# A change to a kernel

A Trainium2 kernel in raw Bass. Each change is traced through the code before it is run; then its result is given, and at the end why.

## The inputs

From the reference program:

~~~python
D_MODEL = 1024
BATCH = 1
SEQ = 256
DEPTH = 2
M_HEADS = 4
M_HEAD_DIM = 128
M_WIDTH = M_HEADS * M_HEAD_DIM
M_CHUNK = 128
CONV_WIDTH = 4
A_HEADS = 8
A_HEAD_DIM = 64
A_WIDTH = A_HEADS * A_HEAD_DIM
MOBA_BLOCK = 256
MOBA_TOPK = 3
Q_CHUNK = 16
REL_BUCKETS = 32
REL_MAX_DIST = 1024
D_FF_DENSE = 2816
N_EXPERTS = 8
TOP_K = 2
D_FF_EXPERT = 3584
N_DENSE = (DEPTH + 1) // 2
N_MOE = DEPTH // 2
EPS = 1e-6
IN_SIZES = (M_WIDTH, M_WIDTH, M_WIDTH, M_WIDTH, M_HEADS, M_HEADS, A_WIDTH, A_WIDTH, A_WIDTH, D_MODEL, D_MODEL)
IN_WIDTH = sum(IN_SIZES)
kernel_name = 'hybrid_mlstm_moba_moe_block'
_drawn_inputs = setup_inputs
def setup_inputs(seed: int = 0) -> dict:
    key = jax.random.key(seed)
    ks = jax.random.split(key, 24)
    f32 = jnp.float32
    def w(k, shape, fan_in):
        return jax.random.normal(k, shape, f32) * (fan_in ** -0.5)
    def gain(k, shape):
        return 1.0 + 0.05 * jax.random.normal(k, shape, f32)
    return {
        'x': jax.random.normal(ks[0], (BATCH, SEQ, D_MODEL), f32),
        'rel_bias': 0.1 * jax.random.normal(ks[1], (REL_BUCKETS, A_HEADS), f32),
        'mix_norm_g': gain(ks[2], (DEPTH, D_MODEL)),
        'w_in': w(ks[3], (DEPTH, D_MODEL, IN_WIDTH), D_MODEL),
        'conv_w': w(ks[4], (DEPTH, CONV_WIDTH, 2 * M_WIDTH), CONV_WIDTH),
        'conv_b': 0.02 * jax.random.normal(ks[5], (DEPTH, 2 * M_WIDTH), f32),
        'igate_b': 0.1 * jax.random.normal(ks[6], (DEPTH, M_HEADS), f32),
        'fgate_b': 3.0 + 3.0 * jax.random.uniform(ks[7], (DEPTH, M_HEADS), f32),
        'mlstm_norm_g': gain(ks[8], (DEPTH, M_WIDTH)),
        'q_norm_g': gain(ks[9], (DEPTH, A_HEAD_DIM)),
        'k_norm_g': gain(ks[10], (DEPTH, A_HEAD_DIM)),
        'w_branch_a': w(ks[11], (DEPTH, M_WIDTH, D_MODEL), M_WIDTH),
        'w_branch_b': w(ks[12], (DEPTH, A_WIDTH, D_MODEL), A_WIDTH),
        'w_out': w(ks[13], (DEPTH, D_MODEL, D_MODEL), D_MODEL),
        'ffn_norm_g': gain(ks[14], (DEPTH, D_MODEL)),
        'dense_w_gate': w(ks[15], (N_DENSE, D_MODEL, D_FF_DENSE), D_MODEL),
        'dense_w_up': w(ks[16], (N_DENSE, D_MODEL, D_FF_DENSE), D_MODEL),
        'dense_w_down': w(ks[17], (N_DENSE, D_FF_DENSE, D_MODEL), D_FF_DENSE),
        'router_w': w(ks[18], (N_MOE, D_MODEL, N_EXPERTS), D_MODEL),
        'expert_w_gate': w(ks[19], (N_MOE, N_EXPERTS, D_MODEL, D_FF_EXPERT), D_MODEL),
        'expert_w_up': w(ks[20], (N_MOE, N_EXPERTS, D_MODEL, D_FF_EXPERT), D_MODEL),
        'expert_w_down': w(ks[21], (N_MOE, N_EXPERTS, D_FF_EXPERT, D_MODEL), D_FF_EXPERT),
    }
def setup_inputs(seed=0):
    import zlib
    import numpy as np
    out = dict(_drawn_inputs(seed))
    spreads = {}
    factors = {'igate_b': 64.0, 'q_norm_g': 4.535, 'k_norm_g': 3.655}
    for name, (base, spread) in spreads.items():
        noise = np.random.default_rng([zlib.crc32(name.encode()), seed]).standard_normal(out[name].shape)
        drawn = base * np.exp(spread * noise) if base else spread * noise
        out[name] = jnp.asarray(drawn.astype(out[name].dtype))
    for name, factor in factors.items():
        out[name] = (out[name] * factor).astype(out[name].dtype)
    return out
~~~

## The kernel

This version passes the check below. Parts that the changes do not touch are left out, as marked.

~~~python
from contextlib import ExitStack
import concourse.bass as bass
from concourse import mybir
F32 = mybir.dt.float32
F32R = mybir.dt.float32r
I32 = mybir.dt.int32
ALU = mybir.AluOpType
ACT = mybir.ActivationFunctionType
AX = mybir.AxisListType.X
P = 128
D = 1024
KT = D // P
S = 256
A = S // P
# ... lines 15 to 20 left out
NE, FE = 8, 3584
# ... lines 22 to 26 left out
PARTS, EXPERT_PARTS = 6, 4
AHEAD, EXPERT_AHEAD = 4, 3
CONV_SPLITS = {1: 11, 3: 12, 5: 13, 6: 14, 7: 15}
COLS = 512
MIX = 60
FFD = FD // COLS * 12 + 6
FFE = FE // COLS * 12
# ... lines 34 to 36 left out
EX0 = 2 * MIX + FFD
SHORT = EX0 - FOUR_PARTS
UNITS = FFE // 2
# ... lines 40 to 51 left out
NARROW = P // 2
# ... lines 53 to 60 left out
R_MIXG, R_FFNG, R_CONVW, R_CONVB, R_MNG, R_QG, R_KG = 0, 16, 32, 96, 112, 120, 122
# ... lines 62 to 67 left out
        for kind, cc in (("gate", c), ("up", c), ("down", c - 1)):
# ... lines 69 to 73 left out
FOUR, TWO, SINGLE = (0, 1, 2, 3), (4, 5), 6
TURNS = 4
RUN = RING // 2
ROW, ROWS = FE, 2 * KT
RUN_ROWS = RUN * UNIT // ROW
NARROW_STEPS = ROWS + 2 * (FE // COLS)
WIDE_ROWS = 7 * ROWS // 2
def job_items(narrow):
    order = [("up" if r % 2 else "gate", r // 2) if narrow else ("up" if r // KT else "gate", r % KT) for r in range(ROWS)]
    rows = [(unit, r // RUN_ROWS // 2, r // RUN_ROWS % 2, r % RUN_ROWS, r % RUN_ROWS * ROW, ROW)
# ... lines 84 to 93 left out
    for kind in ("gate", "up"):
# ... lines 95 to 115 left out
DENSE_W = [COLS] * (FD // COLS) + [FD % COLS]
EXPERT_W = [COLS] * (FE // COLS)
def program(nc, x_in, rel_bias, mix_norm_g, w_in, conv_w, conv_b, igate_b, fgate_b, mlstm_norm_g,
            q_norm_g, k_norm_g, w_branch_a, w_branch_b, w_out, ffn_norm_g, dense_gate, dense_up, dense_down,
            router_w, expert_gate, expert_up, expert_down, consts, bucket_hot, bucket_mask, bias_rows, out):
    with ExitStack() as ctx:
        def sb(name, shape, dt=F32):
            return ctx.enter_context(nc.sbuf_tensor(name, shape, dt))
        def sem(name):
            return ctx.enter_context(nc.semaphore(name))
# ... lines 126 to 141 left out
        vec = sb("vec", [P, P])
# ... lines 143 to 147 left out
        pick = sb("pick", [P, A, P])
# ... lines 149 to 167 left out
        def mb(name, shape, dt=F32):
            return mix.enter_context(nc.sbuf_tensor(name, shape, dt))
# ... lines 170 to 179 left out
        def fb(name, shape, dt=F32):
            return ffn.enter_context(nc.sbuf_tensor(name, shape, dt))
# ... lines 182 to 188 left out
        def eb(name, shape, dt=F32):
            return moe.enter_context(nc.sbuf_tensor(name, shape, dt))
# ... lines 191 to 199 left out
        y_lo = once_of.enter_context(nc.sbuf_tensor("y_lo", [P, COLS], F32R))
# ... lines 201 to 204 left out
        y_hi = eb("y_hi", [P, D], F32R)
# ... lines 206 to 211 left out
        spread = eb("spread", [P, 2, A, P], F32R)
# ... lines 213 to 215 left out
        x_narrow = eb("x_narrow", [P, KT, NARROW])
# ... lines 217 to 219 left out
        wide_lo = jT_lo[:].rearrange("p k t -> p (k t)")
        junk_rows, xn_v = gb[:], xn[:]
# ... lines 222 to 246 left out
        pA = ctx.enter_context(nc.psum_tensor("pA", [P, 4, 512], F32))
        pB = ctx.enter_context(nc.psum_tensor("pB", [P, 4, 512], F32))
# ... lines 249 to 255 left out
        def bank_as(bank, *dims):
            n = 1
            for d in dims:
                n *= d
            names = "abc"[:len(dims)]
            kw_ = {c: d for c, d in zip(names, dims)}
            return bank[:, 0:n].rearrange(f"p ({' '.join(names)}) -> p {' '.join(names)}", **kw_)
        B0, B1, B2, B3 = [pA[:, i, :] for i in range(4)]
        B4, B5, B6, B7 = [pB[:, i, :] for i in range(4)]
# ... lines 265 to 418 left out
        first_at = {unit: u for u, unit in enumerate(first_units())}
        assert len(first_at) == UNITS
        @block.sync
        def _(sp):
# ... lines 423 to 425 left out
            rows = [(R_FFNG, ffn_norm_g.rearrange("l (k p) -> (l k) p", p=P)),
# ... lines 427 to 485 left out
            def once_free(g, use):
# ... lines 487 to 495 left out
                elif name == "parts":
                    sp.wait_ge(s["w_used"], EX0 - EXPERT_PARTS + 2 * (k % 2) + 2)
                elif name == "ga":
                    sp.wait_ge(s["logit_psum"], 1)
            def part_free(j, at_pass, run, at, size):
                owner, before = (j, at_pass - 1) if at_pass else (j - 1, UNITS // RING - 1)
                places = range(at // UNIT, -(-(at + size) // UNIT))
                if owner == 0:
                    sp.wait_ge(s["n_used"], max(first_of_ring[len(ring_of_first) - RING + RUN * run + q] for q in places) + 1)
                elif not is_narrow(owner):
# ... lines 506 to 510 left out
                    sp.wait_ge(s["w_lo_done"], EX0 + FFE * wide_before(owner) + last + 1)
                else:
# ... lines 513 to 516 left out
                    sp.wait_ge(s["n_used"], UNITS + NARROW_STEPS * (narrow_before(owner) - 1) + last + 1)
            def slot_free(u):
                if ring_of_first[u] < RING:
                    first_free(*RING_SLOTS[ring_of_first[u]])
                else:
                    sp.wait_ge(s["n_used"], first_of_ring[ring_of_first[u] - RING] + 1)
            first_order = first_units()
            def expert(e, j, part=None):
                gate, up, down = [w[0][bass.ds(e, 1)] for w in (expert_gate, expert_up, expert_down)]
                gate, up = [w.rearrange("e (k p) n -> p (e k) n", p=P) for w in (gate, up)]
# ... lines 527 to 594 left out
            for a in range(A):
                for half in range(2):
                    sp.wait_ge(s["summed" if half else "last_added"], a + 1)
                    cols = slice(512 * half, 512 * (half + 1))
                    sp.dma_start(out[0, P * a:P * (a + 1), cols], x[:, a, cols]).then_inc(s["stored"], 16)
# ... lines 600 to 627 left out
        PAIR = P + NARROW
# ... lines 629 to 643 left out
        def _(pe):
            mm = nc.tensor.matmul
            def piece(m, work, j=0, between=None, block0=None):
                pe.wait_ge(s["w_lo_done"], piece_count(m, j))
                hi, lo = halves_slot(m)
                for g, (o, (lh, ll), cols, first, swap) in enumerate(work):
                    if between and g == between[0]:
                        between[1]()
                    for n, (l, r) in enumerate(((lh, hi), (lh, lo), (ll, hi))):
                        r = r[:, cols[0]:cols[1]]
                        ins = mm(o, r if swap else l, l if swap else r, start=first and n == 0, stop=True,
                                 skip_group_check=True)
# ... lines 656 to 678 left out
            mm(B3[:, R_MIXG:R_FFNG], vec_rows[R_MIXG:R_FFNG, :], ident[R_MIXG:R_FFNG, R_MIXG:R_FFNG],
               is_transpose=True, start=True, stop=True, skip_group_check=True).then_inc(s["vec_psum"], 1)
# ... lines 681 to 695 left out
            def narrow(q, wq):
                pe.wait_ge(s["wg_lo_done"], wq)
                for k in range(KT):
                    pe.wait_ge(s["hT_lo_done"], 4 * q + k // 2 + 1)
                    mm(B5[0:16, 0:S], wg[:, k, :], hT_hi[:, k, :], start=(k == 0), stop=True, skip_group_check=True)
                    ins = mm(B5[0:8, 0:S], wg_hi[:, k, :], hT_lo[:, k, :], start=False, stop=True,
                             skip_group_check=True)
# ... lines 703 to 711 left out
            def mixer(layer):
                m0 = M0[layer]
                def chunks(a, b):
                    for t in range(a, b):
                        i, q = t // 4, t % 4
                        banks = [pA[:, 2 * (i % 2) + n, :] for n in range(2)]
# ... lines 718 to 743 left out
                if layer == 0:
# ... lines 745 to 748 left out
                    mm(B6[0:AH, 0:BT], rb_sb, hot_sb, start=True, stop=True).then_inc(s["brow_psum"], 1)
                pe.wait_ge(s["lf_ready"], layer + 1)
                mm(B5[:, 0:8], block_of(TRIU), LF, start=True, stop=True).then_inc(s["cum_psum"], 1)
# ... lines 752 to 762 left out
                mm(B7[:, 0:8], block_of(LAST), ST0, start=True, stop=True).then_inc(s["mulast_psum"], 1)
# ... lines 764 to 818 left out
                def logits(pair):
# ... lines 820 to 823 left out
                    for i in range(2):
                        lanes = slice(AD * i, AD * (i + 1))
                        mm(pB[:, i, 0:P], qaT[lanes, pair, 0:P], kaT[lanes, pair, 0:P], start=True, stop=True,
                           skip_group_check=True)
                    for i in range(2):
                        lanes = slice(AD * i, AD * (i + 1))
                        mm(pB[:, i, P:P + S], qaT[lanes, pair, P:S], kaT[lanes, pair, :], start=False, stop=True,
                           skip_group_check=True).then_inc(s["lg_psum"], 1)
# ... lines 832 to 839 left out
                def weigh(pair):
# ... lines 841 to 844 left out
                    for n, (a, lo, hi) in enumerate(((0, 0, S), (1, P, S))):
                        for i in range(2):
                            h = 2 * pair + i
                            ins = mm(B7[AD * i:AD * (i + 1), c0 + lo:c0 + hi], av[:, a, AD * h:AD * (h + 1)],
                                     PT[i][:, S * n:S * n + hi - lo], start=(pair % 2 == 0 and n == 0), stop=True,
                                     skip_group_check=True)
# ... lines 851 to 863 left out
                def turn_block(half, a):
                    pe.wait_ge(s["x_ready"], 8 + 2 * half + a + 1)
                    for i in range(4):
                        k = 4 * half + i
                        bank, c = (B4, i - 2) if (half, a) == (1, 1) and i >= 2 else (pA[:, 2 * (1 - half) + a, :], i)
# ... lines 869 to 939 left out
            for kind, c, at, n in dense_order:
                if kind == "gate" and c:
                    pe.wait_ge(s["silu_done"], c)
# ... lines 943 to 949 left out
                for q in range(n):
# ... lines 951 to 962 left out
                    else:
                        if kind == "gate" and c == 0:
                            pe.wait_ge(s["hT_lo_done"], 4 + q + 1)
                        banks = [pA[:, (0 if kind == "gate" else 2) + a, :] for a in range(A)]
                        chunk_piece(m, q, DENSE_W[c], banks, gT_hi, gT_lo, A)
# ... lines 968 to 983 left out
            def keep_busy(n):
                for i in range(n):
                    mm(B0, ident, cst[:, 0:4, :], start=True, stop=True)
# ... lines 987 to 989 left out
            mm(B7[:, 0:16], block_of(STRICT), sel_v, start=True, stop=True, skip_group_check=True)
            mm(B7[:, 8:24], block_of(ONES), sel[:, 0:1, :].broadcast_to([P, 2, NE]), start=False, stop=True,
               skip_group_check=True)
            mm(B7[:, 16:24], block_of(ONES), sel[:, 1, :], start=False, stop=True, skip_group_check=True)\
                .then_inc(s["rank_psum"], 1)
            NCX = len(EXPERT_W)
            D0 = len(DENSE_W)
            T0 = 2 * D0
            def gather_pair(n):
                pe.wait_ge(s["pick_ready"], n + 2)
                for b in range(4):
                    for h in range(2):
                        for a in range(A):
# ... lines 1003 to 1010 stand in the diff
                        for a in range(A):
# ... lines 1012 to 1030 stand in the diff
                if a or half:
# ... lines 1032 to 1039 stand in the diff
                for part in range(2):
                    if part:
                        pe.wait_ge(s["y_lo_done"], 2 * n + 2)
                    for half in range(2):
                        rows = slice(NARROW * half, NARROW * (half + 1))
                        ins = mm(banks[half], spread[rows, kind, a, :], (y_lo if part else y_hi)[rows, 0:512],
                                 start=part == 0 and (start or half == 0), stop=True, skip_group_check=True)
# ... lines 1047 to 1056 stand in the diff
                        pe.wait_ge(s["silu_done"], D0 + NCX * w + min(c + 2, NCX))
                    if kind == "down" and c == 0:
                        pe.wait_ge(s["aT_lo_done"], T0 + NCX * w + k + 1)
                        if k == 0:
                            pe.wait_ge(s["y_hi_done"], 2 * j)
                            pe.wait_ge(s["y_lo_done"], 2 * j)
                            pe.wait_ge(s["added"], 4 * j)
                    if kind == "down":
                        row_piece(m, c, (k, c) == (0, 0), [[B2, B3]], ex_hi[:, k % 2], ex_lo[:, k % 2], 1, w)
                    elif c == SINGLE:
                        chunk_piece(m, k // 2, COLS, [w_bank(c)], jT_hi, jT_lo, 1, j=w)
                    else:
                        row_piece(m, k, k == 0, [[w_bank(c), w_bank(c + 1)]], jT_hi, jT_lo, 1, w)
                    if t in TURN_AT:
                        cc = TURN_AT.index(t)
                        pe.wait_ge(s["act_done"], D0 + NCX * w + max(cc + 1, 2))
                        if cc == 1:
                            pe.wait_ge(s["act_done"], D0 + NCX * w + 3)
                        if cc > 1:
                            pe.wait_ge(s["aT_lo_done"], T0 + NCX * w + cc - 1)
# ... lines 1077 to 1085 stand in the diff
            def narrow_job(i, j, behind, ahead, w=0):
                def unit(kind, c, n):
                    u = first_at[kind, c, n]
                    wait_first_unit(pe, u)
                    return [unit_half(u, h) for h in range(2)]
                def gate_or_up(kind, c, k, weights):
                    rows = n_gate(c) if kind == "gate" else n_up(c)
                    return mm(n_bank(c)[rows, :], x_narrow[:, k, :], weights, start=(k == 0), stop=True,
                              skip_group_check=True)
                def column(halves_, at):
                    return halves_[at // 2][:, COLS * (at % 2):COLS * (at % 2 + 1)]
                def gates_ups(name, i):
                    if name == "single":
                        gate, up = unit("gate", name, i), unit("up", name, i)
                        for n in range(4):
                            gate_or_up("gate", SINGLE, 4 * i + n, column(gate, n))
                            ins = gate_or_up("up", SINGLE, 4 * i + n, column(up, n))
                        ins.then_inc(s["n_used"], 2)
                        return
                    chunks_, per = (FOUR, 1) if name == "four" else (TWO, 2)
                    for kind in ("gate", "up"):
                        halves_ = unit(kind, name, i)
                        for n in range(per):
                            for m, c in enumerate(chunks_):
                                ins = gate_or_up(kind, c, per * i + n, column(halves_, len(chunks_) * n + m))
                        ins.then_inc(s["n_used"], 1)
                def row(kind, k):
                    at_pass, run, slot = item_at[True][kind, k]
                    wait_item(pe, True, kind, k, w)
                    weights = run_part(run, slot * ROW, ROW)
                    for c in range(NCX):
                        if (kind, k, c) == ("gate", 0, SINGLE) and behind == "wide":
                            pe.wait_ge(s["y_hi_done"], 2 * j)
                            pe.wait_ge(s["y_lo_done"], 2 * j)
                        if (kind, k, c) == ("up", KT - 1, SINGLE):
                            turn_acts(0)
                        ins = gate_or_up(kind, c, k, weights[:, COLS * c:COLS * (c + 1)])
                        if (kind, k) == ("up", KT - 1) and c != SINGLE:
                            ins.then_inc(s["n_ups"], 1)
                    ins.then_inc(s["n_used"], 1)
                def turn_acts(p):
                    pe.wait_ge(s["n_act_done"], NCX * i + min(2 * p + 2, NCX))
                    for q in range(4):
                        ins = turn(n_turn_bank(p)[:, P * q:P * (q + 1)], ex_act[:, p % 2, P * q:P * (q + 1)], q == 0)
                    ins.then_inc(s["n_turn_psum"], 1)
                def down(c):
                    pe.wait_ge(s["n_turned"], TURNS * i + c // 2 + 1)
                    acts = act_narrow[:, c // 2 % 2, :, n_up(c)]
                    for n in range(2):
                        if behind:
                            u = 2 * c + n
                            if ("down", u) in item_at[True]:
                                wait_item(pe, True, "down", u, w)
                            weights = run_part(u // RUN, u % RUN * UNIT, UNIT)
                            halves_ = [weights[:, PIECE * h:PIECE * (h + 1)] for h in range(2)]
                        else:
                            halves_ = unit("down", c, n)
                        for h in range(2):
                            for o in range(2):
                                ins = mm(B2[NARROW * o:NARROW * (o + 1), :], acts[:, 2 * n + h, :],
                                         halves_[h][:, COLS * o:COLS * (o + 1)], start=(c == 0 and n == 0 and h == 0),
# ... lines 1147 to 1155 stand in the diff
                            scatter_half(j - 1, (k - 1) // 2, (k - 1) % 2, behind == "wide")
                    pe.wait_ge(s["added"], 4 * j)
                    down(0)
                    turn_acts(1)
                    down(1)
                    turn_acts(2)
                else:
                    for k in range(KT):
                        pe.wait_ge(s["n_x_ready"], k // (KT // 2) + 1)
# ... lines 1165 to 1177 left out
                down(3)
                if not behind:
                    for k in range(KT // 4):
                        gates_ups("single", k)
                if ahead:
                    pe.wait_ge(s["n_turned"], TURNS * i + 3)
                    pe.wait_ge(s["spread_ready"], j + 1)
                    if ahead == "wide":
# ... lines 1186 to 1192 stand in the diff
                    pe.wait_ge(s["spread_ready"], j + 1)
                    for a in range(A):
                        mm(sum_bank(a, 1), ident, x[:, a, 512:], start=True, stop=True, skip_group_check=True)
# ... lines 1196 to 1207 stand in the diff
            with pe.Fori(0, rounds) as i:
                job(2 * i + 2, i)
                narrow_job(i + 2, 2 * i + 3, "wide", "wide", i + 1)
            job(2 * rounds + 2, rounds)
            narrow_job(rounds + 2, 2 * rounds + 3, "wide", None, rounds + 1)
        @block.scalar
        def _(eng):
            f = nc.scalar.activation
# ... lines 1216 to 1221 left out
            cap = [EX0]
            def split_to(m_end, w=0, j=0):
                while nxt[0] < min(m_end, cap[0]):
                    m = nxt[0]
                    wait_loaded(eng, m, w)
                    parts = EXPERT_PARTS if m >= SHORT + EXPERT_PARTS else PARTS
                    if m >= PARTS:
                        eng.wait_ge(s["w_used"], piece_count(m - parts, w))
                    f(like_raw(m, halves_slot(m)[0]), raw_slot(m),
                      ACT.Copy).then_inc(s["w_hi_done"], 1)
                    nxt[0] += 1
            def after(m, w=0, j=0):
                split_to(m + 1 + (EXPERT_AHEAD if m >= EX0 else AHEAD), w, j)
# ... lines 1235 to 1244 left out
            def rms_half(q, half):
                for a in range(A):
                    eng.wait_ge(s["x_ready"], 4 * (q - 1) + 2 * half + a + 1)
                    cols = slice(512 * half, 512 * (half + 1))
                    link(f(junk_v[:, a, cols], x[:, a, cols], ACT.Square, accum_out=SS[:, a:a + 1]))
# ... lines 1250 to 1277 left out
            def mixer(layer):
# ... lines 1279 to 1290 left out
                if layer == 0:
                    split_to(m0 + 7 + AHEAD)
                    eng.wait_ge(s["vec_psum"], 2)
                    f(vec[:, R_FFNG:NVEC], B4[:, R_FFNG:NVEC], ACT.Copy).then_inc(s["vec_ready"], 1)
# ... lines 1295 to 1327 left out
                for a in range(A):
                    eng.wait_ge(s["sT_psum"], A * layer + a + 1)
                    f(sT[:, a], bank_as(pB[:, a, :], MH, P), ACT.Copy).then_inc(s["sT_ready"], 1)
# ... lines 1331 to 1352 left out
                def gate(i, func=ACT.Sigmoid):
# ... lines 1354 to 1371 left out
                def heads_hi(b):
                    eng.wait_ge(s["o_psum"], AH // 2 * layer + 2 * b + 2)
                    f(obT_hi[:, 2 * b:2 * b + 2, :], bank_as(B7, 2, S), ACT.Copy).then_inc(s["obT_hi_done"], 1)
                for h in range(AH):
# ... lines 1376 to 1387 left out
                    f(PT[h % 2], B6[:, 0:384], ACT.Copy).then_inc(s["PT_ready"], 1)
# ... lines 1389 to 1397 left out
                for b in range(4):
# ... lines 1399 to 1401 left out
                    f((hT_hi, gT_hi)[layer][:, 2 * b:2 * b + 2, :], bank_as(pA[:, b, :], 2, S), ACT.Copy).then_inc(s["yT_hi"], 1)
# ... lines 1403 to 1415 left out
            f(vec[:, R_MIXG:R_FFNG], B3[:, R_MIXG:R_FFNG], ACT.Copy).then_inc(s["vec_ready"], 1)
            mixer(0)
            ta, en = turns(dense_order), ends(dense_order)
            for t in range(FFD):
                for c, w in enumerate(DENSE_W):
                    if t == en["gate", c]:
# ... lines 1422 to 1428 left out
                        ins.then_inc(s["silu_done"], 1)
# ... lines 1430 to 1449 left out
            for a in range(A):
                f(xn_v[:, a, :], x[:, a, :], ACT.Copy, scale=RSTD[:, a:a + 1]).then_inc(s["xn_ready"], 1)
# ... lines 1452 to 1454 left out
            NCX, D0 = len(EXPERT_W), len(DENSE_W)
            T0 = 2 * D0
            def gathered(j):
                for b in range(4):
                    eng.wait_ge(s["gather_psum"], 2 * j + b + 1)
# ... lines 1460 to 1470 left out
            def job(j, w):
                cap[0] = EX0 + FFE
                for t in range(FFE):
                    for c in range(NCX):
                        if t == SILU_AT[c]:
                            after(EX0 + t, w, j)
                            f(grouped(wide_act(c)), spaced(w_bank(c)), ACT.Silu).then_inc(s["silu_done"], 1)
                        if t == TURN_AT[c]:
                            after(EX0 + t, w, j)
                            eng.wait_ge(s["aT_psum"], T0 + NCX * w + c + 1)
                            f(ex_hi[:, c % 2], bank_as(turn_bank(c), 4, P), ACT.Copy).then_inc(s["aT_hi_done"], 1)
# ... lines 1482 to 1484 left out
            def narrow_job(i, j, behind, ahead, w=0):
                for c in range(NCX):
                    last = ("up", "four", KT - 1) if c in FOUR else ("up", "two", 3) if c in TWO else ("up", "single", 1)
                    if not behind:
                        eng.wait_ge(s["n_used"], first_at[last] + 1)
                    elif c != SINGLE:
                        eng.wait_ge(s["n_ups"], (NCX - 1) * w + c + 1)
                    else:
                        eng.wait_ge(s["n_used"], UNITS + NARROW_STEPS * w + ROWS)
# ... lines 1494 to 1502 left out
                eng.wait_ge(s["n_used"], UNITS + NARROW_STEPS * w + NARROW_STEPS if behind else UNITS)
# ... lines 1504 to 1507 left out
                f(y_hi[:, 0:512], B2, ACT.Copy, scale=slot_gate[:, kind:kind + 1]).then_inc(s["y_hi_done"], 2)
# ... lines 1509 to 1521 left out
        def _(eng):
# ... lines 1523 to 1530 left out
            def split_to(m_end, j=0):
                while nxt[0] < min(m_end, cap[0]):
                    m = nxt[0]
                    eng.wait_ge(s["w_hi_done"], piece_count(m, j))
                    hi, lo = halves_slot(m)
                    tt(like_raw(m, lo), raw_slot(m), like_raw(m, hi.bitcast(F32)), ALU.subtract).then_inc(s["w_lo_done"], 1)
                    nxt[0] += 1
# ... lines 1538 to 1556 left out
            def router_weights():
                eng.wait_ge(s["in_narrow"], 16 * 3)
                eng.wait_ge(s["gate_psum"], 2)
                gain = vec[:, R_FFNG + KT:R_FFNG + 2 * KT].unsqueeze(2).broadcast_to([P, KT, NE])
                link(nc.vector.memset(router, 0.0))
                nc.vector.tensor_reduce(fold, ident.rearrange("p (g c) -> p c g", g=4)[:, 0:NE, :], AX, ALU.add)
                tt(router[:, :, 0:NE], wg_raw[:], gain, ALU.mult).then_inc(s["router_ready"], 1)
# ... lines 1564 to 1566 left out
            def narrow_rows(n):
                eng.wait_ge(s["narrow_psum"], n)
                nc.vector.tensor_copy(narrow_sb[:], B5[0:16, 0:S]).then_inc(s["narrow_rows"], 1)
            def mixer(layer):
# ... lines 1571 to 1601 left out
                def conv_evac(i):
                    after(m0 + 4 * i + 3)
                    tt(conv_in[:, 4 * i:4 * i + 4, TAPS - 1:],
                       pA[:, 2 * i:2 * i + 2, :].rearrange("p b (f t) -> p (b f) t", f=2),
                       rbc[:].unsqueeze(1).broadcast_to([P, 4, S]), ALU.mult).then_inc(s["conv_evac"], 1)
                conv_evac(0)
                split_to(m0 + 4 + AHEAD)
                if layer == 0:
                    eng.wait_ge(s["brow_psum"], 1)
                    tt(brow_sb, B6[0:AH, 0:BT], bmask_sb, ALU.add).then_inc(s["brow_ready"], 1)
# ... lines 1612 to 1687 left out
                tt(sov, sov, CRMS.unsqueeze(2).broadcast_to([P, A * MH, MD]), ALU.mult).then_inc(s["ha_ready"], 1)
# ... lines 1689 to 1702 left out
                tt(qkh, qkh, QRMS.unsqueeze(2).broadcast_to([P, 4 * AH, AD]), ALU.mult).then_inc(s["qkn_ready"], 1)
# ... lines 1704 to 1795 left out
            for t in range(FFD):
                for c, w in enumerate(DENSE_W):
                    if t == en["up", c]:
                        after(DN0 + t)
                        eng.wait_ge(s["silu_done"], c + 1)
# ... lines 1801 to 1825 left out
            for a in range(A):
                eng.wait_ge(s["narrow_psum"], NL + a + 1)
                nc.vector.tensor_copy(parts_sb[:, P * a:P * (a + 1)], (B6, B5)[a][:, 0:P]).then_inc(s["narrow_rows"], 1)
# ... lines 1829 to 1831 left out
            def wide(t):
# ... lines 1833 to 1864 left out
            ins.then_inc(s["pick_ready"], 1)
            counts, places = plan[:, 0:NE], plan[:, 8:8 + JOBS]
            ranks, narrow, far = [plan[:, c:c + NE] for c in (26, 34, 42)]
# ... lines 1868 to 1913 left out
            def choose(j, kind):
# ... lines 1915 to 1930 left out
                numbers = cst[:, IOTA if kind == "wide" else IOTA_NARROW, :]
                for a in range(A):
                    ts(places_of[:, a, :], numbers[:, 0:NARROW] if kind == "second" else numbers, cur[:, a, 0:1], None,
                       ALU.is_equal)
                    ins = ts(gates_of[:, a, :], numbers, cur[:, a, 0:1], cur[:, a, 1:2], ALU.is_equal, ALU.mult)
                ins.then_inc(s["pick_ready"], 1)
            def spread_out(n, kind, bank):
                eng.wait_ge(s["spread_psum"], n + 1)
                turned_gates = bank[:, 0:A * P]
                nc.vector.tensor_reduce(slot_gate[:, kind:kind + 1], turned_gates, AX, ALU.add)
                ts(spread[:, kind], bank_as(bank, A, P), 0.0, None, ALU.is_gt).then_inc(s["spread_ready"], 1)
            def output_lo(n, lo, bank, kind, halves_done):
                eng.wait_ge(s["y_hi_done"], 2 * n + halves_done)
                cols = slice(512 * (halves_done - 1), 512 * halves_done) if kind == "wide" else slice(0, 512)
                gate = slot_gate[:, 0:1] if kind in ("wide", "first") else slot_gate[:, 1:2]
                stt(lo, bank, gate, y_hi[:, cols].bitcast(F32), ALU.mult, ALU.subtract)\
                    .then_inc(s["y_lo_done"], 1 if kind == "wide" else 2)
            def choose_first():
                gate_table()
                for a in range(A):
                    ins = ts(gated[:, a, :], pick[:, a, :], gates[:, a, 0:1], None, ALU.mult)
                ins.then_inc(s["plan_ready"], 1)
            NCX, D0 = len(EXPERT_W), len(DENSE_W)
            T0 = 2 * D0
            def gathered(w, j):
                for b in range(4):
                    eng.wait_ge(s["xg_hi_done"], 4 * w + b + 1)
                    for h in range(2):
                        k = 2 * b + h
                        ins = stt(jT_lo[:, k, :], pB[:, b, PAIR * h:PAIR * h + P], col(R_FFNG + KT + k),
                                  jT_hi[:, k, :].bitcast(F32), ALU.mult, ALU.subtract)
                    ins.then_inc(s["xg_lo_done"], 1)
                eng.wait_ge(s["gather_psum"], 2 * j + 2)
                rows = pB[:, :, 0:2 * PAIR].rearrange("p b (h t) -> p b h t", h=2)[:, :, :, P:]
                gain = vec[:, R_FFNG + KT:R_FFNG + 2 * KT].rearrange("p (b h) -> p b h", h=2).unsqueeze(3)\
                    .broadcast_to([P, 4, 2, NARROW])
                tt(x_narrow[:].rearrange("p (b h) t -> p b h t", h=2), rows, gain, ALU.mult).then_inc(s["n_x_ready"], 1)
            def add_half(n, a, half, bank):
                eng.wait_ge(s["scatter_psum"], 4 * n + 2 * a + half + 1)
                y = x[:, a, 512 * half:512 * (half + 1)]
                tt(y, bank, y, ALU.add).then_inc(s["added"], 1)
            def job(j, w):
                cap[0] = EX0 + FFE
                for t in range(FFE):
                    for c in range(NCX):
                        if t == PRODUCT_AT[c]:
                            after(EX0 + t, w)
                            eng.wait_ge(s["silu_done"], D0 + NCX * w + c + 1)
                            tt(grouped(wide_act(c)), spaced(w_bank(c)), grouped(wide_act(c)), ALU.mult)\
                                .then_inc(s["act_done"], 1)
                        if t == TURN_AT[c]:
                            after(EX0 + t, w)
# ... lines 1983 to 1992 stand in the diff
                after(EX0 + FFE - 1, w)
# ... lines 1994 to 2010 stand in the diff
                    eng.wait_ge(s["n_turn_psum"], TURNS * i + p + 1)
                    nc.vector.tensor_copy(act_narrow[:, p % 2], bank_as(n_turn_bank(p), 4, P)).then_inc(s["n_turned"], 1)
                def product(c):
                    rows = n_up(c)
                    eng.wait_ge(s["n_silu_done"], NCX * i + c + 1)
                    acts = grouped(ex_act[rows, c // 2 % 2])
                    tt(acts, spaced(n_bank(c)[rows, :]), acts, ALU.mult).then_inc(s["n_act_done"], 1)
                if not behind:
# ... lines 2019 to 2022 left out
                else:
                    for a in range(A):
                        for half in range(2):
                            add_half(j - 1, a, half, B2)
                if ahead:
                    choose(j + 1, ahead)
                if ahead == "wide":
                    choose(j + 2, "second")
                if behind:
# ... lines 2032 to 2038 left out
                    product(SINGLE)
                    turned(2)
                else:
                    for c in FOUR:
                        product(c)
                    for p in range(2):
                        turned(p)
                    for c in TWO:
                        product(c)
                    turned(2)
                    product(SINGLE)
                if ahead == "wide":
# ... lines 2051 to 2060 stand in the diff
                output_lo(j, y_lo[:], B2, "narrow" if behind else "first", 2)
                if not ahead:
                    for a in range(A):
                        eng.wait_ge(s["scatter_psum"], 4 * j + 2 * a + 1)
# ... lines 2065 to 2071 stand in the diff
            rounds = load_pair_count(eng)
            with eng.Fori(0, rounds) as i:
                job(2 * i + 2, i)
                narrow_job(i + 2, 2 * i + 3, "wide", "wide", i + 1)
            job(2 * rounds + 2, rounds)
            narrow_job(rounds + 2, 2 * rounds + 3, "wide", None, rounds + 1)
def tables():
    import numpy as np
# ... lines 2080 to 2088 left out
    c[:, IOTA_NARROW] = r % NARROW
# ... lines 2090 to 2096 left out
    mask = np.broadcast_to(np.where(past, 0, NEG).astype(np.float32), (AH, BT))
# ... lines 2098 to 2115 left out
~~~

## The check

Each version is built for the chip and then run in the instruction-level simulator with its race detector on. The run must end, and the outputs must be finite and agree with the reference within bounds. A version can fail by a data race, a semaphore race, a deadlock, NaN or inf, wrong values, a read of memory that it has not written, or a refusal by the build. The simulator fills memory that was never written with NaN and refuses most reads of bytes that still belong to an earlier tile.

## Change 1, to the kernel above

~~~diff
--- before.py
+++ after.py
@@ -1003,8 +1003,8 @@
                             ins = mm(pB[:, b, PAIR * h:PAIR * (h + 1)], xn_v[:, a, P * (2 * b + h):P * (2 * b + h + 1)],
                                      pair_pick[:, a, :], start=(h == 0 and a == 0), stop=True, skip_group_check=True)
                     ins.then_inc(s["gather_psum"], 1)
-            def gather_first(banks):
-                pe.wait_ge(s["pick_ready"], 1)
+            def gather_narrow(n, banks):
+                pe.wait_ge(s["pick_ready"], n + 1)
                 for half in range(2):
                     for i in range(KT // 2):
                         k = KT // 2 * half + i
@@ -1012,19 +1012,11 @@
                             ins = mm(banks[half][:, NARROW * i:NARROW * (i + 1)], xn_v[:, a, P * k:P * (k + 1)],
                                      pick[:, a, 0:NARROW], start=(i == 0 and a == 0), stop=True, skip_group_check=True)
                     ins.then_inc(s["gather_psum"], 1)
-            def gather_narrow(n, bank):
-                pe.wait_ge(s["pick_ready"], n + 1)
-                for k in range(KT):
-                    for a in range(A):
-                        ins = mm(bank[:, NARROW * k:NARROW * (k + 1)], xn_v[:, a, P * k:P * (k + 1)],
-                                 pick[:, a, 0:NARROW], start=(k == 0 and a == 0), stop=True, skip_group_check=True)
-                    if k % 4 == 3:
-                        ins.then_inc(s["gather_psum"], 1)
             def turn_gated(bank, rows):
                 for a in range(A):
                     ins = turn(bank[:, P * a:P * (a + 1)], rows[:, a, :], a == 0)
                 ins.then_inc(s["spread_psum"], 1)
-            def scatter_half(n, a, half, wide, kind=0):
+            def scatter_half(n, a, half, wide):
                 pe.wait_ge(s["y_hi_done"], 2 * n + 2)
                 pe.wait_ge(s["y_lo_done"], 2 * n + 2)
                 pe.wait_ge(s["spread_ready"], n + 1)
@@ -1032,8 +1024,8 @@
                     pe.wait_ge(s["added"], 4 * n + 2 * a + half)
                 cols = slice(512 * half, 512 * (half + 1)) if wide else slice(0, 512)
                 rows = slice(0, P) if wide else slice(NARROW * half, NARROW * (half + 1))
-                mm(B2, spread[rows, kind, a, :], y_hi[rows, cols], start=True, stop=True, skip_group_check=True)
-                mm(B2, spread[rows, kind, a, :], (wide_lo if wide else y_lo)[rows, cols], start=False, stop=True,
+                mm(B2, spread[rows, 0, a, :], y_hi[rows, cols], start=True, stop=True, skip_group_check=True)
+                mm(B2, spread[rows, 0, a, :], (wide_lo if wide else y_lo)[rows, cols], start=False, stop=True,
                    skip_group_check=True).then_inc(s["scatter_psum"], 1)
             def scatter_narrow(n, a, banks, kind=1, start=True):
                 pe.wait_ge(s["y_hi_done"], 2 * n + 2)
@@ -1047,10 +1039,12 @@
                         if part:
                             ins.then_inc(s["scatter_psum"], 1)
             def job(j, w):
-                pe.wait_ge(s["n_x_ready"], w + 4)
+                pe.wait_ge(s["n_x_ready"], w + 5)
                 pe.wait_ge(s["spread_ready"], j + 1)
                 for t, (kind, k, c) in enumerate(pieces):
                     m = EX0 + t
+                    if (kind, k, c) in (("gate", 0, SINGLE), ("up", 0, SINGLE)):
+                        pe.wait_ge(s["added"], 4 * j - (2 if kind == "gate" else 0))
                     if kind == "gate":
                         pe.wait_ge(s["xg_lo_done"], 4 * w + k // 2 + 1)
                     if kind == "up" and k < 2:
@@ -1077,9 +1071,12 @@
                         for q in range(4):
                             ins = turn(turn_bank(cc)[:, P * q:P * (q + 1)], wide_act(cc)[:, P * q:P * (q + 1)], q == 0)
                         ins.then_inc(s["aT_psum"], 1)
-                    if t in (30, 34, 38, 42):
-                        n = (30, 34, 38, 42).index(t)
-                        scatter_half(j - 1, n // 2, n % 2, False, 1)
+                    if t == 3:
+                        scatter_narrow(j - 1, 0, (B2, B0))
+                    if t == 31:
+                        pe.wait_ge(s["silu_done"], D0 + NCX * w + NCX)
+                        pe.wait_ge(s["added"], 4 * j - 2)
+                        scatter_narrow(j - 1, 1, (B2, B0))
                     if t == 71:
                         pe.wait_ge(s["spread_ready"], j + 1)
                         turn_gated(B5, next_gated)
@@ -1147,9 +1144,12 @@
                                          stop=True, skip_group_check=True)
                         ins.then_inc(s["n_used"], 1)
                 if behind:
-                    pe.wait_ge(s["n_x_ready"], i + 2)
+                    if behind == "wide":
+                        pe.wait_ge(s["n_x_ready"], i + 3)
                     pe.wait_ge(s["spread_ready"], j if behind == "wide" else j + 1)
                     for k in range(KT):
+                        if behind == "narrow":
+                            pe.wait_ge(s["n_x_ready"], 3 + k // (KT // 2))
                         for kind in ("gate", "up"):
                             row(kind, k)
                         if 1 <= k <= 4:
@@ -1186,7 +1186,7 @@
                         gather_pair(j + 1)
                         turn_gated(B0, gated)
                     else:
-                        gather_narrow(j + 1, B6)
+                        pe.wait_ge(s["pick_ready"], j + 2)
                         turn_gated(B7, gated)
                 turn_acts(3)
                 if not ahead:
@@ -1196,12 +1196,14 @@
                 down(4)
                 down(5)
                 down(6)
+                if ahead == "narrow":
+                    gather_narrow(j + 1, (B6, B5))
                 if not ahead:
                     for a in range(A):
                         scatter_narrow(j, a, (sum_bank(a, 0), sum_bank(a, 1)), start=False)
             keep_busy(1)
             pe.wait_ge(s["xn_ready"], 2)
-            gather_first((B6, B3))
+            gather_narrow(0, (B6, B3))
             narrow_job(0, 0, None, "narrow")
             narrow_job(1, 1, "narrow", "wide")
             rounds = load_pair_count(pe)
@@ -1983,10 +1985,10 @@
                             eng.wait_ge(s["aT_hi_done"], T0 + NCX * w + c + 1)
                             tt(ex_lo[:, c % 2], bank_as(turn_bank(c), 4, P), ex_hi[:, c % 2].bitcast(F32),
                                ALU.subtract).then_inc(s["aT_lo_done"], 1)
-                    if t in (32, 36, 40, 44):
-                        split_to(EX0 + t + 1 + EXPERT_AHEAD, w)
-                        n = (32, 36, 40, 44).index(t)
-                        add_half(j - 1, n // 2, n % 2, B2)
+                    if t in (0, 31):
+                        split_to(EX0 + (t + 6 if t == 0 else t + 3), w)
+                        for half in range(2):
+                            add_half(j - 1, t // 31, half, (B2, B0)[half])
                     if t == 75:
                         after(EX0 + t, w)
                         spread_out(j + 1, 1, B5)
@@ -1994,17 +1996,13 @@
                 nxt[0] -= FFE
                 for half in range(2):
                     output_lo(j, wide_lo[:, 512 * half:512 * (half + 1)], pA[:, 2 + half, :], "wide", half + 1)
-            def gathered_narrow(j, bank):
-                eng.wait_ge(s["gather_psum"], 2 * j + 2)
-                gain = vec[:, R_FFNG + KT:R_FFNG + 2 * KT].unsqueeze(2).broadcast_to([P, KT, NARROW])
-                tt(x_narrow[:], bank_as(bank, KT, NARROW), gain, ALU.mult).then_inc(s["n_x_ready"], 1)
-            def gathered_first(banks):
+            def gathered_narrow(j, parts):
                 for half in range(2):
-                    eng.wait_ge(s["gather_psum"], half + 1)
+                    eng.wait_ge(s["gather_psum"], 2 * j + half + 1)
                     k0 = KT // 2 * half
                     gain = vec[:, R_FFNG + KT + k0:R_FFNG + KT + k0 + KT // 2].unsqueeze(2)\
                         .broadcast_to([P, KT // 2, NARROW])
-                    tt(x_narrow[:, k0:k0 + KT // 2], bank_as(banks[half], KT // 2, NARROW), gain, ALU.mult)\
+                    tt(x_narrow[:, k0:k0 + KT // 2], bank_as(parts[half], KT // 2, NARROW), gain, ALU.mult)\
                         .then_inc(s["n_x_ready"], 1)
             def narrow_job(i, j, behind, ahead, w=0):
                 def turned(p):
@@ -2051,10 +2049,11 @@
                     gathered(w, j + 2)
                     spread_out(j + 1, 0, B0)
                 if ahead == "narrow":
-                    eng.wait_ge(s["n_used"], first_at["up", "single", 1] + 1)
-                    gathered_narrow(j + 1, B6)
                     spread_out(j + 1, 1, B7)
                 turned(3)
+                if ahead == "narrow":
+                    eng.wait_ge(s["n_used"], UNITS)
+                    gathered_narrow(j + 1, (B6, B5))
                 if ahead == "wide":
                     cap[0] = EX0 + AHEAD
                     split_to(EX0 + AHEAD, w)
@@ -2065,7 +2064,7 @@
                         eng.wait_ge(s["added"], 4 * j)
                         y = x[:, a, 0:512]
                         tt(y, sum_bank(a, 0), y, ALU.add).then_inc(s["last_added"], 1)
-            gathered_first((B6, B3))
+            gathered_narrow(0, (B6, B3))
             choose_first()
             narrow_job(0, 0, None, "narrow")
             narrow_job(1, 1, "narrow", "wide", 0)
~~~

### Trace

1. Hunks in order.
 a. `gather_first` becomes `gather_narrow(n, banks)`: two banks, `pick_ready` n+1, `gather_psum` +2. The one-bank form goes.
 b. `scatter_half` loses `kind` and uses `spread[rows, 0, a, :]`.
 c. `job` start waits `n_x_ready` w+5; new `added` waits stand before gate and up SINGLE at k=0.
 d. Four scatters at t=30..42 become `scatter_narrow(j - 1, a, (B2, B0))` at t=3 and t=31.
 e. `behind` path: `n_x_ready` i+3 if wide, 3 + k//4 if narrow.
 f. The gather for job 1 moves after `down(6)`, into B6 and B5; a `pick_ready` wait stays in its old place.
 g. Vector: adds at t=0 and t=31, from B2 and B0; `gathered_narrow` takes two banks, after `turned(3)` and an `n_used` wait on UNITS.

2. `n_x_ready` counts. Job 0's gather gives 2, job 1's now 2, so 4. `gathered(w, ...)` adds one, so the first wide job sees 5 and `w + 5` with w=0 is right. `narrow_job(2, 3, "wide", ...)` waits i+3 = 5, which is right for the round w=1. Job 1 waits 3 for k=0..3 and 4 for k=4..7. The values agree.

3. `gather_psum` counts. Job 0 gives 2 and job 1 gives 4 in all. Vector waits `2 * j + half + 1`: 1, 2, then 3, 4. `gather_pair` adds 4 for two jobs, and `gathered` for j+2=3 still waits 2*3+2 = 8. The counts close.

4. Pieces of the wide job. FFE = 7*12 = 84: per kind, 8 rows of 3 pair pieces plus 4 SINGLE pieces make 28; gate takes 28, up 28, down 28. Would the wait before gate SINGLE at k=0 come before the scatter that feeds it? The order list is left out. A SINGLE piece covers two k values (`k // 2`), which suggests t=6, and vector's `split_to` of EX0+6 supplies pieces 0 to 5 first. The second pair matches: t=31 splits to EX0+34, and up SINGLE would be t=34. Nothing printed shows a cycle.

5. `added` and `scatter_psum` counts. `scatter_narrow` increments once per half at part 1, so two per a. `add_half(n, a, half, ...)` waits 4n+2a+half+1, which matches. At t=31 PE waits `added` 4j-2, the two adds of a=0, so the second scatter may reuse B2 and B0. The `silu_done` wait of all seven chunks covers the gate SINGLE bank, if that bank is B0; `w_bank` is left out.

6. First scatter at t=3, half 0 into B2. What did B2 hold? The narrow job j-1 accumulates its `down` there: `mm(B2[NARROW * o:...`. Its readers are scalar, `f(y_hi[:, 0:512], B2, ...)` with `y_hi_done` +2, and then vector, `output_lo(j, y_lo[:], B2, ...)`, which waits `y_hi_done`, reads B2 and gives `y_lo_done` +2.

7. `scatter_narrow` waits `y_hi_done` 2n+2 at its head. `y_lo_done` is awaited only under `if part:`. Part 0 writes `banks[0]` = B2 with start true. So the new write of B2 and vector's read of B2 wait on the same event, and neither waits on the other. The removed call went through `scatter_half`, which waits `y_hi_done` and `y_lo_done` before its first matmul. The other caller of `scatter_narrow` passes `sum_bank` banks.

8. Does an earlier PE wait cover it? At job start come `n_x_ready` w+5 and `spread_ready` j+1; vector gives both in `gathered` and `spread_out`, printed before `output_lo`. `xg_lo_done` comes from `gathered` too. Pieces t=0..3 wait `w_lo_done` for m = EX0..EX0+3. Vector's narrow job sets `cap[0] = EX0 + AHEAD` with AHEAD = 4 and runs `split_to(EX0 + AHEAD, w)` before `output_lo`, so exactly these four pieces are split ahead of the B2 read. Piece t=4 would be the first whose split follows `output_lo`, and the scatter stands after t=3. Apart from the scatter's own wait under `if part:`, the `y_lo_done` wait of 2*j comes only with `("down", 0)`. Nothing printed orders the write after the read; `row_piece` is left out.

9. The PSUM page of the Trainium skill says that a TensorE write beside a VectorE access in one bank and quadrant is not arbitrated by hardware and corrupts reads, so the order has to come from a semaphore. B2 has none here. The values could come out right when the four pieces take long enough, but the accesses are unordered.

10. B0 in the same scatter. `turn_gated(B0, gated)` is read by `spread_out(j + 1, 0, B0)`, and `spread_ready` j+1 is awaited at job start. B0 closes.

11. The gather for job 1 into B6 and B5. `down(6)` waits `n_turned` 4, which follows `turned(3)` and vector's products, so the earlier readers of those banks are done. `x_narrow` is rewritten after `n_used` = UNITS, when every gate and up of job 0 has run. That side closes.

12. The other side: job 1 starts row k=0 after `n_x_ready` 3, which covers only B6. Vector may still be reading B5 for half 1, which ends with count 4 and is awaited at k=4. `row` writes all seven `n_bank(c)` with start at k=0. Each chunk fills one bank, gate on one 64-row half and up on the other, and B2 is taken by `scatter_half` at k=1..4 while the row sums accumulate. Seven chunks need the other seven banks, B5 among them. The mapping is left out, but the count leaves no spare bank. `spread_ready` 2 comes from `spread_out` before `gathered_narrow`, so it does not order this. This would be a second unordered write, met earlier in the program. The `wait_item` for weights concerns loads, not vector's read.

13. `scatter_half` with kind 0: its remaining caller is the narrow path for job j-1, whose first call after job 0 used the default 0 as well. No change in value.

14. Weighing. Two places have PE writing a PSUM bank that vector may still read: B5 at the start of narrow job 1, and B2 at t=3 of each wide job. The second rests on printed lines except `row_piece`, the first on a bank count. Semaphore totals agree, and no deadlock shows. Forecast: the race detector should report a PSUM data race.

Verdict before the run: it fails with a data race (chance of passing: 7 in 100).

### Result

The version failed with a data race.

~~~text
PsumBankConflict: PSUM bank conflict (core 0): DVE READ(pB) and the earlier PE WRITE(pB) both use PSUM bank 5, partitions 64-95, and nothing orders them: the earlier instruction is PE instruction #3164 and engine DVE is only synchronized with PE instructions through #3160.
Prior Instruction I-6092 :  PE Matmult out=[dt.float32@pB_set+131584:[[2048, 64], [1, 512]]] in=[dt.float32@first_run_set+1536:[[14336, 128], [1, 512]], dt.float32@x_narrow_set:[[512, 128], [1, 64]]] start_tensor_calc=True stop_tensor_calc=True tile_size=(128, 64) tile_position=(0, 64) 
Current Instruction I-12377 : DVE TensorTensor wait:S[gather_psum]>=4 out=[dt.float32@x_narrow_set+256:[[512, 128], [1, 256]]] in=[dt.float32@pB_set+512:[[2048, 128], [1, 256]], dt.float32@vec_set+28:[[128, 128], [1, 4], [0, 64]]] op=AluOpType.mult  update:S[n_x_ready]++1
~~~

## Trying a fix

Step 12 found it: DVE's TensorTensor after gather_psum 4 reads bank 5, half 1 of gathered_narrow, while PE #3164, the row matmul at k=0, writes it after only n_x_ready 3. The first row needs 4. Steps 7 and 8's B2 gap needs y_lo_done before t=3's scatter.

~~~diff
--- before.py
+++ after.py
@@ -1073,4 +1073,5 @@
                         ins.then_inc(s["aT_psum"], 1)
                     if t == 3:
+                        pe.wait_ge(s["y_lo_done"], 2 * j)
                         scatter_narrow(j - 1, 0, (B2, B0))
                     if t == 31:
@@ -1145,10 +1146,7 @@
                         ins.then_inc(s["n_used"], 1)
                 if behind:
-                    if behind == "wide":
-                        pe.wait_ge(s["n_x_ready"], i + 3)
+                    pe.wait_ge(s["n_x_ready"], i + 3)
                     pe.wait_ge(s["spread_ready"], j if behind == "wide" else j + 1)
                     for k in range(KT):
-                        if behind == "narrow":
-                            pe.wait_ge(s["n_x_ready"], 3 + k // (KT // 2))
                         for kind in ("gate", "up"):
                             row(kind, k)
~~~

For job 1, i + 3 is 4, given after Vector has read both B6 and B5, and nothing in that read waits on job 1's rows. The B2 wait asks for 2 * j, which the same scatter already awaits before part 1, so neither wait should close a cycle. The remaining risk is a hidden fault: the left-out piece order and bank maps decide whether t=3 and t=31 are safe places for B0. Chance of passing: 82 in 100.

The patched version passed the check.

The run confirms both waits together, not either alone, and the patched version was not run on a chip. The patch cures the B5 fault. It gives up the split start of job 1: chunks 0 to 2 of gate row 0 also wait for the B5 read. The write in the message reads its weights from column 1536 = 3 * `COLS`, so chunk 3 is the one that writes B5. A wait just before chunk 3 should keep that overlap, but it was not run. The forecast left the piece order and bank maps open; the pass shows no fault there.

## Why change 1 failed

The deciding rule comes from the message and the PSUM page of the Trainium skill: a TensorE write and a VectorE access of one bank and quadrant need a semaphore between them. A half of the operand being ready does not free the bank that holds the other half. Before the change the gather filled B6 alone, and i+2 = 3 before row 0 followed its only read.

A chip could be harmed: for accesses that overlap in time the page reports wrong reads and error 1004, and a write that comes before the read overwrites unread gathered values.

The trace in hindsight. Step 12 decided it by counting banks: fourteen half-banks outside B2 fill all seven other banks, B5 included. Recounted, this holds, though `n_bank` is left out. Step 12 also placed this fault earlier in the program than the B2 one, which the result bears out; step 14 only listed the two.

The second fault, in steps 7 and 8, is likely: part 0 of `scatter_narrow` writes B2 at t=3 after `y_hi_done` only, while `output_lo` may still read B2. The first run stopped earlier, and no run had the B5 fault mended without the B2 wait, so none showed it. The patched version does not have it: it waits `y_lo_done` 2*j before that scatter.

Step 4's t=6 for gate SINGLE was a guess, and steps 5 and 8 left `w_bank` and `row_piece` open.

To carry over. When a gather that filled one PSUM bank is split over two and the consumer's wait is split with it, check for each bank which semaphore value follows its last read and whether the next TensorE write of that bank is ordered after that value, by its own wait or through a chain of waits, not only whether the operand half is ready.
